# A change to a kernel

A Trainium2 kernel in raw Bass. Each change is traced through the code before it is run; then its result is given, and at the end why.

## The inputs

From the reference program:

~~~python
D_MODEL = 2048
BATCH = 1
SEQ = 512
DEPTH = 1
CHUNK = 64
N_MIXERS = 2
EPS = 1e-6
SSM_EXPAND = 2
D_INNER = SSM_EXPAND * D_MODEL
SSM_HEADDIM = 64
SSM_HEADS = D_INNER // SSM_HEADDIM
SSM_GROUPS = 8
SSM_HEADS_PER_GROUP = SSM_HEADS // SSM_GROUPS
SSM_STATE = 128
SSM_CONV = 4
SSD_CHUNK = CHUNK
CONV_DIM = D_INNER + 2 * SSM_GROUPS * SSM_STATE
SSM_IN = D_INNER + CONV_DIM + SSM_HEADS
DT_MIN = 1e-3
DT_MAX = 1e-1
POOL_EXPAND = 2
D_POOL = POOL_EXPAND * D_MODEL
POOL_WINDOWS = (2, 4, 8, 16)
POOL_GROUPS = len(POOL_WINDOWS)
POOL_GROUP_DIM = D_POOL // POOL_GROUPS
D_MIX = D_MODEL
D_RNN = D_MIX // 2
RNN_BLOCKS = 16
RNN_BLOCK = D_RNN // RNN_BLOCKS
CONV_WIDTH = 4
LRU_C = 8.0
MLA_HEADS = 8
QK_NOPE = 128
QK_ROPE = 64
V_HEAD = 128
D_ATT = MLA_HEADS * V_HEAD
Q_LORA = 512
KV_LORA = 512
ROPE_THETA = 10000.0
Q_BLOCK = 128
IN_SPLITS = (D_RNN, D_RNN, Q_LORA, KV_LORA, QK_ROPE, D_ATT)
D_IN = D_RNN + D_RNN + Q_LORA + KV_LORA + QK_ROPE + D_ATT
ADA_SCALE = 0.5
def setup_inputs(seed=0):
    out = dict(first_inputs(seed))
    for name, value in second_inputs(seed + 1).items():
        if name != "x":
            out[name + "_2"] = value
    return out
def setup_inputs(seed=0):
    import zlib
    import numpy as np
    out = dict(_drawn_inputs(seed))
    spreads = {}
    factors = {'ssm_conv_b': 5.634,
     'b_ada_2': 5.668,
     'conv_b_2': 8.0,
     'b_rg_a_2': 200.0,
     'b_rg_x_2': 64.0,
     'q_a_norm_2': 8.0,
     'w_uq_2': 3.723,
     'kv_a_norm_2': 8.0,
     'q_norm_nope_2': 8.0,
     'q_norm_rope_2': 8.0,
     'k_norm_nope_2': 8.0,
     'k_norm_rope_2': 8.0,
     'w_rg_a_2': 2.772}
    for name, (base, spread) in spreads.items():
        noise = np.random.default_rng([zlib.crc32(name.encode()), seed]).standard_normal(out[name].shape)
        drawn = base * np.exp(spread * noise) if base else spread * noise
        out[name] = __import__('jax').numpy.asarray(drawn.astype(out[name].dtype))
    for name, factor in factors.items():
        out[name] = (out[name] * factor).astype(out[name].dtype)
    return out
~~~

## The kernel

This version passes the check below. Parts that the changes do not touch are left out, as marked.

~~~python
from contextlib import ExitStack
import numpy as np
import concourse.bass as bass
from concourse import mybir
F32 = mybir.dt.float32
F32R = mybir.dt.float32r
I32 = mybir.dt.int32
ALU = mybir.AluOpType
ACT = mybir.ActivationFunctionType
AX_X = mybir.AxisListType.X
P = 128
SEQ = 512
NT = SEQ // P
D = 2048
KB = D // P
# ... lines 16 to 28 left out
RING = 4
UKT = 4
UCOL = 256
UNIT = UKT * UCOL
UPP = KB // UKT
PANELS = 5
GU = PANELS * UPP
DT_UNITS = KB // UKT
ADA = 3 * D
ADA_COLS = ADA // GROUPS
ROW_CONV_W = (0, 48, 128, 176)
ROW_LN, ROW_QA, ROW_KVA = 96, 112, 116
ROW_NORM = 224
# ... lines 42 to 47 left out
NOPE, ROPE, VH = 128, 64, 128
QH = NOPE + ROPE
PAIRS = ATT_HEADS // 2
LORA_KB = 4
COL_QKV, COL_KR, COL_GA = 2048, 3072, 3136
LRU_C = 8.0
SM_SCALE = float(QH) ** -0.5
SERIES_TO = 0.25
NEG = -1.0e30
TKT, TCOL = 2, 512
# ... lines 58 to 61 left out
OUT_PANELS = D // TCOL
# ... lines 63 to 65 left out
U_RNN = U_OUT1 + OUT_PANELS * OUT1_UPP
# ... lines 67 to 69 left out
U_KR = U_GA + GA_PANELS * UPP
U_PAIR = U_KR + DT_UNITS
# ... lines 72 to 83 left out
        self.eng, self.sem, self.n, self.base = eng, sem, 0, 0
    def done(self, instruction):
        instruction.then_inc(self.sem, 1)
        self.n += 1
    def wait(self, behind=0):
        self.eng.wait_ge(self.sem, self.base + (self.n - behind))
# ... lines 90 to 98 left out
def build_program(nc, x, ln_g, final_g, ssm_w_in, ssm_conv_w, ssm_conv_b, ssm_dt_bias, ssm_a_log, ssm_d,
# ... lines 100 to 103 left out
    with ctx:
        sem_names = {}
        def sem(name):
            assert name not in sem_names
            sem_names[name] = ctx.enter_context(nc.semaphore(name))
            return sem_names[name]
        def sb(name, shape, dt=F32, scope=ctx):
            return scope.enter_context(nc.sbuf_tensor(name, shape, dt))
# ... lines 112 to 114 left out
        ada_part = nc.dram_tensor("ada_part", (P, ADA), F32).ap()
        ps = ctx.enter_context(nc.psum_tensor("ps", [P, 8, 512], F32))
# ... lines 117 to 119 left out
        ident = sb("ident", [P, P])
        ones = sb("ones", [P, P])
        cols = sb("cols", [P, 4 * P])
        ysq = sb("ysq", [P, SEQ])
        small = sb("small", [P, 64])
        yrs, x1ss, x1rs = small[:, 0:4], small[:, 4:8], small[:, 8:12]
        rsq, rskv, krs = small[:, 12:16], small[:, 16:20], small[:, 20:24]
        shc, scc = small[:, 24:40], small[:, 40:56]
# ... lines 128 to 193 left out
        qkvc = sb("qkvc", [P, 2 * LORA_KB, SEQ], F32, scope2)
        scope_f = ExitStack()
        gr = sb("gr", [P, RNN_BLOCKS, SEQ], F32, scope_f)
        h_hi = sb("h_hi", [P, KB, SEQ], F32R, scope_f)
        h_lo = sb("h_lo", [P, KB, SEQ], F32R, scope_f)
# ... lines 199 to 205 left out
        q_tok = sb("q_tok", [P, NT, 2, QH], F32, scope_a)
        kv_tok = sb("kv_tok", [P, NT, 2, NOPE + VH], F32, scope_a)
        sqt = sb("sqt", [P, NT, 2, QH], F32, scope_a)
        prob = sb("prob", [P, 2, SEQ], F32, scope_a)
        pt = sb("pt", [P, NT, SEQ], F32, scope_a)
        qt = sb("qt", [P, 2, SEQ], F32, scope_a)
        kt = sb("kt", [P, 2, SEQ], F32, scope_a)
        qpt = sb("qpt", [P, SEQ], F32, scope_a)
        kpt = sb("kpt", [P, SEQ], F32, scope_a)
        vt = sb("vt", [P, NT, 2, VH], F32, scope_a)
        qpe = sb("qpe", [P, NT, 2, ROPE], F32, scope_a)
# ... lines 217 to 219 left out
        gain_c = sb("gain_c", [P, 2], F32, scope_a)
# ... lines 221 to 227 left out
        y2_lo = sb("y2_lo", [P, KB, SEQ], F32R, scope_z)
        xo = sb("xo", [P, NT, TCOL], F32, scope_z)
        oo = sb("oo", [P, NT, TCOL], F32, scope_z)
        scope_z.close()
        scope2.close()
        scope_e = ExitStack()
        x1t = sb("x1t", [P, NT, D], F32, scope_e)
# ... lines 235 to 242 stand in the diff
        invf = sb("invf", [P, ROPE // 2], F32, scope_e2)
        ra = [ysq[:, i * P:(i + 1) * P].rearrange("p (t n) -> p t n", t=NT) for i in range(3)]
        le = [ysq[:, 3 * P + i * RNN_BLOCKS:3 * P + (i + 1) * RNN_BLOCKS] for i in range(4)]
        scope_e2.close()
# ... lines 247 to 262 left out
        unit_used = sem("unit_used")
# ... lines 264 to 315 left out
        x1g_squared = sem("x1g_squared")
        x1_summed = sem("x1_summed")
# ... lines 318 to 324 stand in the diff
        ada_cols_ready = sem("ada_cols_ready")
        xh_ready = sem("xh_ready")
        h_turned = sem("h_turned")
        h_mod_ready = sem("h_mod_ready")
        h_hi_ready = sem("h_hi_ready")
# ... lines 330 to 347 left out
        mask_ready = sem("mask_ready")
# ... lines 349 to 351 left out
        kr_squared = sem("kr_squared")
        latent_squared = sem("latent_squared")
        latent_summed = sem("latent_summed")
        latent_var_ready = sem("latent_var_ready")
        latent_std_ready = sem("latent_std_ready")
        c_hi_ready = sem("c_hi_ready")
        c_lo_ready = sem("c_lo_ready")
        kpe_ready = sem("kpe_ready")
        kpe_turned = sem("kpe_turned")
        kpt_ready = sem("kpt_ready")
        q_read = sem("q_read")
        kv_read = sem("kv_read")
# ... lines 364 to 370 left out
        pe_turned = sem("pe_turned")
        qk_ready = sem("qk_ready")
        v_ready = sem("v_ready")
# ... lines 374 to 377 left out
        prob_turned = sem("prob_turned")
        pt_ready = sem("pt_ready")
        head_summed = sem("head_summed")
# ... lines 381 to 387 left out
        z_bank_freed = sem("z_bank_freed")
# ... lines 389 to 409 left out
        def _(sp):
# ... lines 411 to 438 left out
            def body(g, prev, cur):
                if not cur:
                    return
                for u in range(GU):
# ... lines 443 to 458 left out
                    for to, rows_, at, n in loads:
                        sp.dma_start(to, rows_[:, :, bass.ds(at, n)]).then_inc(raw_landed[s], 16)
# ... lines 461 to 470 left out
            def load(unit, slot, view, src):
                sp.wait_ge(lo_ready, unit)
# ... lines 473 to 494 left out
            def load_x1(i):
# ... lines 496 to 501 left out
                sp.dma_start(x1p[:], x_tok[:, :, bass.ds(at, TCOL)]).then_inc(x_in_landed, 16)
# ... lines 503 to 515 left out
            sp.sem_inc(x1_free, 16)
# ... lines 517 to 523 left out
            def load_panel(i, unit, col):
                at = col if isinstance(col, int) else sp.snap(col)
                for u in range(UPP):
                    n = unit + u - RING + 1
                    load(n if isinstance(n, int) else sp.snap(n), u % RING, unit_ap(w_raw, u % RING),
                         w2_rows[:, u * UKT:(u + 1) * UKT, bass.ds(at, UCOL)])
            load_panel(0, U_RNN, 0)
            sp.wait_ge(unit_used, U_RNN - OUT1_UPP // 2)
            sp.wait_ge(x1_free, 16 * OUT_PANELS)
# ... lines 533 to 547 stand in the diff
                load_panel(i, i * UPP + U_RNN, i * UCOL)
            with sp.Fori(0, QKV_PANELS) as i:
                load_panel(i, i * UPP + U_QKV, i * UCOL + COL_QKV)
            with sp.Fori(0, GA_PANELS) as i:
                load_panel(i, i * UPP + U_GA, i * UCOL + COL_GA)
# ... lines 553 to 572 left out
            def out2_rest(i):
# ... lines 574 to 577 left out
                sp.dma_start(xo[:], x1_tok[:, :, bass.ds(at, TCOL)]).then_inc(xo_landed, 16)
                out2_units(i, range(RING, OUT2_UPP))
            out2_units(0, range(RING))
            sp.wait_ge(unit_used, U_OUT2)
            sp.wait_ge(head_read, ATT_HEADS)
            sp.sem_inc(xo_free, 1)
# ... lines 584 to 588 left out
        def _(pool):
# ... lines 590 to 606 left out
            pool.sem_inc(consts_made, 1)
# ... lines 608 to 616 left out
            pool.sem_inc(yt_free, 1)
            def body(g, prev, cur):
# ... lines 619 to 627 left out
                if cur:
                    pool.wait_ge(ada_used, g * KB + KB)
                    pool.dma_start(columns(ada_part, g * ADA_COLS, ADA_COLS), ada_acc[:]).then_inc(ada_stored, 16)
                if prev:
# ... lines 632 to 646 left out
                    pool.sem_inc(yt_free, 1)
            walk(pool, body, st, 2 * GB)
            pool.wait_ge(h_lo_ready, KB)
# ... lines 650 to 652 left out
            pool.sem_inc(gates_free, 1)
# ... lines 654 to 660 left out
            pool.wait_ge(unit_used, U_PAIR)
            pool.wait_ge(rnn_done, RNN_BLOCKS)
            for k, gain in enumerate((q_norm_nope_2, k_norm_nope_2)):
                pool.dma_start(gain_c[:, k:k + 1], gain[0].rearrange("(c o) -> c o", o=1)).then_inc(gains_landed, 16)
# ... lines 665 to 696 left out
        def _(act):
# ... lines 698 to 708 left out
            def hi(g, u):
# ... lines 710 to 714 left out
                else:
                    ahead = u // GU
                    n = u % GU
                    act.wait_ge(raw_landed[s], (g * 7 + 7 * ahead + 1 + 2 + n // RING + n // (3 * UPP)) * 16)
                    act.wait_ge(unit_used, before - RING + 1)
                    n = UNIT
                nc.scalar.activation(w_hi[:, s, 0:n], w_raw[:, s, 0:n], ACT.Copy).then_inc(hi_ready, 1)
            for u in range(DT_UNITS):
                hi(None, u)
            for kb in range(KB):
                act.wait_ge(x_turned, kb + 1)
                nc.scalar.activation(hn_hi[:, kb, :], ps[:, kb % 8, :], ACT.Copy,
                                     scale=cols[:, ROW_LN + kb:ROW_LN + kb + 1]).then_inc(hn_hi_ready, 1)
# ... lines 728 to 736 left out
            def take_raw(g, j):
                act.wait_ge(unit_used, g * GU + (j + 1) * UPP + DT_UNITS)
# ... lines 739 to 751 left out
            def z_tanh(g, j):
                act.wait_ge(unit_used, g * GU + (4 + j) * UPP + DT_UNITS)
# ... lines 754 to 785 left out
            def split_hi(unit, slot, landed):
                act.wait_ge(raw_landed[slot], landed * 16)
                act.wait_ge(unit_used, unit - RING + 1)
                nc.scalar.activation(w_hi[:, slot, :], w_raw[:, slot, :], ACT.Copy).then_inc(hi_ready, 1)
# ... lines 790 to 792 left out
            def y_hi(j):
                for b in (2 * j, 2 * j + 1):
                    if b % 2 == 0:
                        act.wait_ge(y_in_landed[j % 2], 16 * (j // 2 + 1))
                    if b == 0:
                        act.wait_ge(unit_used, U_OUT1)
                    nc.scalar.activation(y_block(b, 0), y_in[:, j % 2, b % 2, :], ACT.Copy,
                                         scale=cols[:, ROW_NORM + b:ROW_NORM + b + 1]).then_inc(y_hi_ready, 1)
# ... lines 801 to 804 left out
            nc.scalar.activation(gz[:], yt[:], ACT.Square).then_inc(y_squared, 1)
# ... lines 806 to 812 left out
            def x1_squares(i):
# ... lines 814 to 822 left out
                act.dma_start(x1_tok[:, :, bass.ds(i * TCOL, TCOL)], x1p[:]).then_inc(x1_free, 16)
# ... lines 824 to 834 left out
                x1_squares(i)
            for n, r in ((1, x1rs), (2, x1rr)):
# ... lines 837 to 852 stand in the diff
            for k in range(2):
                nc.scalar.activation(rope_t[:, k, :, :], ra[1 - k][:], ACT.Sin).then_inc(rope_ready, 1)
            act.wait_ge(h_turned, KB)
            def panels(part, unit, count, dst, lru=None):
                fb = part * 8
                with act.Fori(0, count) as i:
                    for u in range(UPP):
                        if u == UPP - 1:
                            act.wait_ge(f_bank_done, i + (part * 4 + 1))
                            nc.scalar.activation(dst[:, bass.ds(i * 2, 1), :], ps[:, 0:1, :], ACT.Copy
                                                 ).then_inc(f_bank_freed, 1)
                            act.wait_ge(unit_used, i * UPP + (unit + UPP))
                            nc.scalar.activation(dst[:, bass.ds(i * 2 + 1, 1), :], ps[:, 1:2, :], ACT.Copy
                                                 ).then_inc(f_bank_freed, 1)
                            if lru is not None:
                                act.wait_ge(var_ready, i + (lru + 1))
# ... lines 869 to 873 left out
                        if u == 1:
                            act.wait_ge(gates_summed, i + (lru + 1))
# ... lines 876 to 878 left out
                            nc.scalar.activation(lt[3][:], gr[:, bass.ds(j, 1), :].rearrange("p o n -> p (o n)"),
                                                 ACT.Tanh, scale=0.5).then_inc(gates_ready, 1)
                        if u == 2:
                            act.wait_ge(logs_ready, i + (lru + 1))
                            nc.scalar.activation(lt[0][:], lt[1][:], ACT.Exp)
                            nc.scalar.activation(lt[4][:], lt[4][:], ACT.Exp).then_inc(decays_ready, 1)
            panels(0, U_RNN, 4, xr)
            panels(1, U_RNN + 16, 4, gr)
            panels(2, U_QKV, 4, qkvc, 0)
            panels(3, U_GA, 4, ga, 4)
            for u in range(RING):
# ... lines 890 to 904 stand in the diff
            nc.scalar.activation(small[:, 12:24], small[:, 12:24], ACT.Sqrt).then_inc(latent_std_ready, 1)
            act.wait_ge(gains_landed, 64)
# ... lines 907 to 919 stand in the diff
                        act.wait_ge(v_ready, g)
                        nc.scalar.activation(gth[:], ga[:, bass.ds(gp * 2, 2), :], ACT.Tanh, scale=0.5
                                             ).then_inc(ga_tanh_ready, 1)
                    if prev:
                        n = (k % 4 + 1) * P
                        act.wait_ge(max_ready, gp * 8 + k + 1)
                        if k >= 2:
                            act.wait_ge(prob_turned, gp * 8 + k - 1)
                        nc.scalar.activation(prob[:, k % 2, 0:n], ps[:, 4 + k % 2, 0:n], ACT.Exp,
                                             bias=sm[:, 1, k:k + 1], scale=SM_SCALE,
                                             accum_out=sm[:, 2, k:k + 1]).then_inc(exp_ready, 1)
                    if cur and k == 2:
                        act.wait_ge(q_read, g + 1)
                        nc.scalar.activation(sqt[:], q_tok[:], ACT.Square).then_inc(sq_ready, 1)
                    if cur and k == 4:
                        act.wait_ge(kv_read, g + 1)
                        act.wait_ge(q_reduced, g + 1)
                        nc.scalar.activation(sqt[:, :, :, 0:NOPE], kv_tok[:, :, :, 0:NOPE], ACT.Square
                                             ).then_inc(sq_ready, 1)
                    if cur and k == 5:
                        act.wait_ge(nrm_ready, g + 1)
                        nc.scalar.activation(nrm[:], nrm[:], ACT.Sqrt).then_inc(nrm_std_ready, 1)
# ... lines 942 to 948 stand in the diff
            with act.Fori(1, PAIRS) as g:
                pair(g, True, True)
            pair(PAIRS, True, False)
            act.wait_ge(head_read, ATT_HEADS)
            act.wait_ge(unit_used, U_OUT2)
            for b in range(KB):
                src = xr[:, b, :] if b < 8 else ga[:, b - 8, :]
                nc.scalar.activation(y2_hi[:, b, :], src, ACT.Copy).then_inc(y2_hi_ready, 1)
            def out2_panel(i, last):
# ... lines 958 to 962 left out
                act.dma_start(out_tok[:, :, bass.ds(i * TCOL, TCOL)], oo[:]).then_inc(out_stored, 16)
# ... lines 964 to 968 left out
        def _(dve):
# ... lines 970 to 997 left out
            def lo(g, u):
                s = u % RING
                n = UKT * HEADS if g is None else UNIT
                dve.wait_ge(hi_ready, u + 1 if g is None else g * GU + u + DT_UNITS + 1)
# ... lines 1002 to 1006 left out
            dve.wait_ge(unit_used, DT_UNITS)
# ... lines 1008 to 1054 left out
            def ada_rows(g, k):
                dve.wait_ge(ada_landed[k % 2], (g * (KB // 2) + k // 2 + 1) * 16)
# ... lines 1057 to 1062 left out
                dve.wait_ge(ada_used, g * KB + k)
                ins = nc.vector.scalar_tensor_tensor(ada_acc[:], ada_raw[:, k % 2, :], silu_c[:, k:k + 1],
                                                     ada_acc[:], ALU.mult, ALU.add)
                ins.then_inc(ada_used, 1)
# ... lines 1067 to 1095 left out
            def chunk_prepare(gp, c):
# ... lines 1097 to 1102 left out
                for r in range(HPG):
                    ins = nc.vector.tensor_scalar(seg[:, r, :], csb[:, s, r, :], cs[:, r:r + 1], 0.0,
# ... lines 1105 to 1139 left out
            def chunk_skip(gp, c):
# ... lines 1141 to 1143 left out
                for b in range(GB):
                    ins = nc.vector.scalar_tensor_tensor(
# ... lines 1146 to 1194 left out
            def split_lo(unit, slot):
                dve.wait_ge(hi_ready, unit + 1)
                nc.vector.tensor_tensor(w_lo[:, slot, :], w_raw[:, slot, :], w_hi[:, slot, :].bitcast(F32),
                                        ALU.subtract).then_inc(lo_ready, 1)
# ... lines 1199 to 1222 left out
            def x1_panel(i):
                dve.wait_ge(x_in_landed, i * 16 + 16)
                for t in range(NT):
                    if t < NT - 1:
                        dve.wait_ge(d_bank_done, i * (NT - 1) + t + 1)
                    else:
                        dve.wait_ge(unit_used, i * OUT1_UPP + (U_OUT1 + OUT1_UPP))
# ... lines 1230 to 1232 left out
                    dve.sem_inc(d_bank_freed, 1)
# ... lines 1234 to 1240 left out
            def x1_sum(i):
                dve.wait_ge(x1g_squared, i * NT + NT)
                for k, s_ in enumerate((x1ss, x1gs)):
                    part = x1_part[:, k, :]
                    if isinstance(i, int):
                        ins = nc.vector.tensor_copy(s_, part)
                    else:
                        ins = nc.vector.tensor_tensor(s_, s_, part, ALU.add)
                ins.then_inc(x1_summed, 1)
# ... lines 1250 to 1264 left out
            mean_eps(x1rs, x1ss, D).then_inc(x1_mean_ready, 1)
# ... lines 1266 to 1272 left out
            mean_eps(x1rr, x1rr, D).then_inc(x1_mean_ready, 1)
# ... lines 1274 to 1285 left out
            dve.wait_ge(ada_reduced, 2)
            nc.vector.tensor_tensor(shc, ps[:, 4, 0:KB], cols[:, ROW_SHIFT_B:ROW_SHIFT_B + KB], ALU.add)
            nc.vector.scalar_tensor_tensor(scc, ps[:, 5, 0:KB], 1.0, cols[:, ROW_SCALE_B:ROW_SCALE_B + KB],
                                           ALU.add, ALU.add).then_inc(ada_cols_ready, 1)
# ... lines 1290 to 1297 stand in the diff
            for j in range(D // 512):
                at = slice(j * 512, (j + 1) * 512)
                ins = nc.vector.tensor_tensor(gateb[:, at], gateb[:, at], ps[:, j, :], ALU.add)
            st.done(ins)
            st.wait()
            dve.sem_inc(f_bank_freed, 2)
# ... lines 1304 to 1355 left out
            def panels(unit, count, lru=None):
                with dve.Fori(0, count) as i:
                    if lru is not None:
                        st.enter(i + 1, LRU_STEPS)
                        j = i + lru
                        n = i + (lru + 1)
                        xb = xr[:, bass.ds(j, 1), :].rearrange("p o n -> p (o n)")
                        gb = gr[:, bass.ds(j, 1), :].rearrange("p o n -> p (o n)")
# ... lines 1364 to 1373 stand in the diff
            def lru_conv(xb, j):
                st.done(nc.vector.tensor_copy(lc[:], lconst[:, :, bass.ds(j, 1)].rearrange("p k o -> p (k o)")))
                st.wait()
                st.done(nc.vector.tensor_scalar(lt[0][:], xb, lc[:, 3:4], lc[:, 4:5], ALU.mult, ALU.add))
                for k in (2, 1, 0):
                    off = TAPS - 1 - k
                    st.wait()
                    ins = nc.vector.scalar_tensor_tensor(lt[0][:, off:], xb[:, 0:SEQ - off], lc[:, k:k + 1],
# ... lines 1382 to 1384 left out
                ins.then_inc(xc_ready, 1)
# ... lines 1386 to 1419 left out
            dve.wait_ge(unit_used, U_PAIR)
            nc.vector.tensor_copy(kpt[0:ROPE, :], ps[0:ROPE, 0, :]).then_inc(kr_taken, 1)
            for b in range(2 * LORA_KB):
                dve.wait_ge(c_hi_ready, b + 1)
                at = ROW_QA + b
                nc.vector.scalar_tensor_tensor(c_lo[:, b, :], qkvc[:, b, :], cols[:, at:at + 1],
                                               c_hi[:, b, :].bitcast(F32), ALU.mult, ALU.subtract
                                               ).then_inc(c_lo_ready, 1)
# ... lines 1428 to 1434 left out
            dve.wait_ge(latent_summed, 2)
            st.done(mean_eps(small[:, 12:20], ps[:, 4, 0:8], 4 * P))
            st.wait()
            dve.sem_inc(latent_var_ready, 1)
            dve.wait_ge(latent_std_ready, 1)
            st.done(nc.vector.reciprocal(small[:, 12:24], small[:, 12:24]))
            st.wait()
            def rotate(dst, src, shape):
                cos, sin = (rope_t[:, k, :, :] for k in range(2))
                temps = [a[:] for a in rt]
                if len(shape) == 3:
                    temps = [a[:, :, 0, :] for a in rt]
# ... lines 1447 to 1461 left out
            st.wait()
            st.done(nc.vector.tensor_tensor(kr_tok[:], kr_tok[:],
# ... lines 1464 to 1480 stand in the diff
                        st.done(nc.vector.tensor_reduce(sm[:, 0, k:k + 1], ps[:, 4 + k % 2, 0:n], AX_X, ALU.max))
                        st.wait()
                        nc.vector.tensor_scalar(sm[:, 1, k:k + 1], sm[:, 0, k:k + 1], -SM_SCALE, None, ALU.mult
                                                ).then_inc(max_ready, 1)
                    if prev and 1 <= k < 9:
# ... lines 1486 to 1488 left out
                        st.done(nc.vector.reciprocal(sm[:, 3, j:j + 1], sm[:, 2, j:j + 1]))
                        st.wait()
                        nc.vector.tensor_scalar(prob[:, j % 2, 0:n], prob[:, j % 2, 0:n], sm[:, 3, j:j + 1], None,
# ... lines 1492 to 1506 stand in the diff
                        nc.vector.tensor_reduce(nrm[:, 1, :, :], sqt[:, :, :, NOPE:], AX_X, ALU.add
                                                ).then_inc(q_reduced, 1)
# ... lines 1509 to 1516 left out
                    if cur and k == 6:
                        dve.wait_ge(nrm_std_ready, g + 1)
                        nc.vector.reciprocal(nrm[:], nrm[:]).then_inc(nope_normed, 1)
                        dve.wait_ge(nope_normed, g * 2 + 1)
                        for k_, a in ((0, q_tok), (2, kv_tok)):
                            v_ = a[:, :, :, 0:NOPE].rearrange("p t h n -> p (t h) n")
                            ins = nc.vector.tensor_tensor(
                                v_, v_, nrm[:, k_, :, :].rearrange("p t h -> p (t h)").unsqueeze(2).broadcast_to(
                                    [P, 2 * NT, NOPE]), ALU.mult)
                        ins.then_inc(nope_normed, 1)
                if prev:
                    head_out(gp, 1)
                if cur:
                    dve.wait_ge(kv_read, g + 1)
                    nc.vector.tensor_copy(vt[:], kv_tok[:, :, :, NOPE:]).then_inc(v_ready, 1)
            def head_out(gp, h):
                dve.wait_ge(head_summed, gp * 2 + h + 1)
                nc.vector.scalar_tensor_tensor(ga[:, bass.ds(gp * 2 + h, 1), :].rearrange("p o n -> p (o n)"),
# ... lines 1535 to 1551 stand in the diff
                for u in range(OUT2_UPP):
                    if u == OUT2_UPP - 1:
                        dve.wait_ge(xo_landed, i * 16 + 16)
                        dve.wait_ge(out_stored, i * 16 + 16)
                        for t in range(NT):
                            if t < NT - 1:
                                dve.wait_ge(z_bank_done, i * (NT - 1) + t + 1)
                            else:
                                dve.wait_ge(unit_used, i * OUT2_UPP + (U_OUT2 + OUT2_UPP))
                            nc.vector.tensor_tensor(oo[:, t, :], ps[:, t, :], gateb[:, bass.ds(i * TCOL, TCOL)],
                                                    ALU.mult).then_inc(z_bank_freed, 1)
                        dve.wait_ge(z_bank_freed, i * NT + 2 * NT)
                        for t in range(NT):
                            ins = nc.vector.scalar_tensor_tensor(oo[:, t, :], xo[:, t, :], x1rs[:, t:t + 1],
                                                                 oo[:, t, :], ALU.mult, ALU.add)
                        ins.then_inc(o_ready, 1)
                        dve.wait_ge(o_ready, i + 1)
                        dve.sem_inc(xo_free, 1)
# ... lines 1570 to 1575 left out
        def _(pe):
# ... lines 1577 to 1598 left out
            for u in range(DT_UNITS):
                pe.wait_ge(lo_ready, u + 1)
                if u == 0:
                    pe.wait_ge(hn_lo_ready, KB)
# ... lines 1603 to 1606 left out
                mm.then_inc(unit_used, 1)
# ... lines 1608 to 1623 left out
            def project(g, u):
# ... lines 1625 to 1639 left out
                mm.then_inc(unit_used, 1)
# ... lines 1641 to 1687 left out
            def tok_unit(unit_wait, slot, n, lhs, kb0, first, last, freed=None, done=None):
# ... lines 1689 to 1699 left out
                mm.then_inc(unit_used, 1)
# ... lines 1701 to 1709 left out
            for u in range(Y_HALF // TKT, OUT1_UPP):
                if u == Y_HALF // TKT + 1:
                    pe.wait_ge(yt_free, GROUPS)
                    pe.wait_ge(y_squared, 1)
                    for t in range(NT):
                        at = slice(t * P, (t + 1) * P)
                        for k in range(GB + 1):
                            mm = nc.tensor.matmul(ps[:, 4, t:t + 1], gz[:, k, at] if k < GB else ysq[:, at],
                                                  ones[:, 0:1], start=k == 0, stop=k == GB)
                    mm.then_inc(ysq_summed, 1)
                out1_unit(0, u)
            with pe.Fori(1, OUT_PANELS) as i:
# ... lines 1722 to 1736 stand in the diff
            for kb in range(KB):
                pe.wait_ge(xh_ready, (kb // 4 + 1) * NT)
                if kb >= 4:
                    pe.wait_ge(h_mod_ready, kb - 3)
                for t in range(NT):
                    mm = nc.tensor.transpose(ps[:, 4 + kb % 4, t * P:(t + 1) * P], xh[:, t, kb * P:(kb + 1) * P],
                                             ident[:])
                mm.then_inc(h_turned, 1)
            def panels(part, unit, count, lru=None):
                with pe.Fori(0, count) as i:
                    for u in range(UPP):
                        pe.wait_ge(lo_ready, i * UPP + (unit + u + 1))
                        if part == 0:
                            pe.wait_ge(h_lo_ready, (u + 1) * UKT)
                        for n in range(2):
                            if u == 0:
                                pe.wait_ge(f_bank_freed, i * 2 + (part * 8 + n + 1))
# ... lines 1754 to 1760 left out
                        mm.then_inc(unit_used, 1)
                        if lru is not None and u == 1:
                            j = i + (lru + 1)
                            pe.wait_ge(xc_ready, j)
                            pe.wait_ge(wblk_landed, i * 64 + (lru + 1) * 64)
# ... lines 1766 to 1774 left out
            for u in range(DT_UNITS):
                pe.wait_ge(lo_ready, U_KR + u + 1)
                for k in range(UKT):
                    kb = u * UKT + k
                    w = [unit_ap(r, u, ROPE)[:, k, :] for r in (w_hi, w_lo)]
                    mm = three(ps[0:ROPE, 0, :], *w, h_hi[:, kb, :], h_lo[:, kb, :], kb == 0, kb == KB - 1)
                mm.then_inc(unit_used, 1)
            pe.wait_ge(kr_taken, 1)
            for t in range(NT):
# ... lines 1784 to 1805 stand in the diff
                at = slice(qb * P, n)
                out_ = ps[:, 4 + k % 2, 0:n]
                if k >= 2:
                    pe.wait_ge(exp_ready, gp * 8 + k - 1)
                nc.tensor.matmul(out_, qt[:, h, at], kt[:, h, 0:n], start=True, stop=False)
                rows = slice(h * ROPE, (h + 1) * ROPE)
                nc.tensor.matmul(out_, qpt[rows, at], kpt[rows, 0:n], start=False, stop=False)
                nc.tensor.matmul(ps[:, 4 + k % 2, qb * P:n], ident[:], maskn[:], start=False, stop=True
                                 ).then_inc(scored, 1)
            def turn_prob(gp, j):
                qb = j % 4
                pe.wait_ge(prob_ready, gp * 8 + j + 1)
                if j:
                    pe.wait_ge(pt_ready, gp * 8 + j)
# ... lines 1820 to 1822 left out
                mm.then_inc(prob_turned, 1)
            def head_sum(gp, h):
                pe.wait_ge(pt_ready, gp * 8 + 4 * h + 4)
                if h:
                    pe.wait_ge(head_read, gp * 2 + 1)
                for kb in range(NT):
                    mm = nc.tensor.matmul(ps[:, 7, kb * P:], vt[:, kb, h, :], pt[:, kb, kb * P:],
                                          start=kb == 0, stop=kb == NT - 1)
# ... lines 1831 to 1839 stand in the diff
                        if k == 2:
                            pe.wait_ge(q_read, g + 1)
                        if k < 2:
                            tok_unit(g * 4 + (U_PAIR + k + 1), k, 2 * QH, blocks((c_hi, c_lo)), half * TKT, half == 0, half == 1)
# ... lines 1844 to 1852 stand in the diff
                if cur:
                    pe.wait_ge(nope_normed, g * 2 + 2)
                    for h in range(2):
                        for t in range(NT):
                            at = slice(t * P, (t + 1) * P)
                            nc.tensor.transpose(ps[:, h, at], q_tok[:, t, h, 0:NOPE], ident[:])
# ... lines 1859 to 1862 left out
                if cur:
                    pe.wait_ge(rope_turned, g + 1)
                    if prev:
                        pe.wait_ge(exp_ready, g * 8)
                    for t in range(NT):
                        mm = nc.tensor.transpose(ps[:, 4, t * P:(t + 1) * P],
# ... lines 1869 to 1874 stand in the diff
            with pe.Fori(0, OUT_PANELS) as i:
                for u in range(OUT2_UPP):
                    pe.wait_ge(y2_lo_ready, (u + 1) * TKT)
                    tok_unit(i * OUT2_UPP + (U_OUT2 + u + 1), u % RING, TCOL, blocks((y2_hi, y2_lo)), u * TKT,
                             u == 0, u == OUT2_UPP - 1,
                             lambda t: pe.wait_ge(z_bank_freed, i * NT + t + 1), z_bank_done)
# ... lines 1881 to 1897 left out
~~~

## The check

Each version is built for the chip and then run in the instruction-level simulator with its race detector on. The run must end, and the outputs must be finite and agree with the reference within bounds. A version can fail by a data race, a semaphore race, a deadlock, NaN or inf, wrong values, a read of memory that it has not written, or a refusal by the build. The simulator fills memory that was never written with NaN and refuses most reads of bytes that still belong to an earlier tile.

## Change 1, to the kernel above

~~~diff
--- before.py
+++ after.py
@@ -235,8 +235,9 @@
         xh = sb("xh", [P, NT, D], F32, scope_e)
         scope_e.close()
         scope_e2 = ExitStack()
-        sb("under_e2", [P, 2 * NT * D + 2 * KB * SEQ], F32, scope_e2)
-        adab = sb("adab", [P, D], F32, scope_e2)
+        sb("under_ada", [P, 2 * NT * D + 2 * KB * SEQ - ADA], F32, scope_e2)
+        ada_in = sb("ada_in", [P, ADA], F32, scope_e2)
+        h_mod = sb("h_mod", [P, 4, SEQ], F32, scope_e2)
         sb("under_x1p", [P, NT * TCOL], F32, scope_e2)
         rt_i = sb("rt_i", [P, NT], I32, scope_e2)
         rt_f = sb("rt_f", [P, NT], F32, scope_e2)
@@ -318,7 +319,7 @@
         x1_mean_ready = sem("x1_mean_ready")
         x1_std_ready = sem("x1_std_ready")
         x1t_landed = sem("x1t_landed")
-        adab_landed = sem("adab_landed")
+        ada_in_landed = sem("ada_in_landed")
         gateb_landed = sem("gateb_landed")
         rope_in_landed = sem("rope_in_landed")
         ada_reduced = sem("ada_reduced")
@@ -533,15 +534,14 @@
             for t in range(NT):
                 sp.dma_start(x1t[:, t, 0:D - TCOL], x1_rows[t * P:(t + 1) * P, 0:D - TCOL]
                              ).then_inc(x1t_landed, 16)
-            sp.wait_ge(unit_used, U_RNN)
+            sp.wait_ge(unit_used, U_RNN - 2)
             sp.wait_ge(ada_stored, 16 * GROUPS)
-            sp.dma_start(adab[:], ada_part[:, 0:D]).then_inc(adab_landed, 16)
+            for k in range(3):
+                sp.dma_start(ada_in[:, k * D:(k + 1) * D], ada_part[:, k * D:(k + 1) * D]
+                             ).then_inc(ada_in_landed, 16)
             sp.dma_start(rt_i[:], positions_2[0].rearrange("(t p) -> p t", p=P),
                          allow_slow_non_contiguous=True).then_inc(rope_in_landed, 16)
             sp.dma_start(invf[:], inv_freq.partition_broadcast(P)).then_inc(rope_in_landed, 16)
-            for k in (1, 2):
-                sp.wait_ge(ada_reduced, k)
-                sp.dma_start(adab[:], ada_part[:, k * D:(k + 1) * D]).then_inc(adab_landed, 16)
             sp.wait_ge(x1g_ready, NT * OUT_PANELS)
             sp.dma_start(gateb[:], b_ada_2[0, 2 * D:].partition_broadcast(P)).then_inc(gateb_landed, 16)
             with sp.Fori(1, RNN_PANELS) as i:
@@ -837,16 +837,14 @@
                 act.wait_ge(x1_mean_ready, n)
                 nc.scalar.activation(r, r, ACT.Sqrt).then_inc(x1_std_ready, 1)
             act.wait_ge(ada_cols_ready, 1)
-            act.wait_ge(ada_reduced, 3)
             for kb in range(KB):
                 act.wait_ge(h_turned, kb + 1)
                 if kb >= 4:
                     act.wait_ge(h_lo_ready, kb - 3)
-                at = slice(kb % 4 * SEQ, (kb % 4 + 1) * SEQ)
-                nc.scalar.activation(adab[:, at], ps[:, 4 + kb % 4, :], ACT.Identity, bias=shc[:, kb:kb + 1],
+                nc.scalar.activation(h_mod[:, kb % 4, :], ps[:, 4 + kb % 4, :], ACT.Identity, bias=shc[:, kb:kb + 1],
                                      scale=scc[:, kb:kb + 1]).then_inc(h_mod_ready, 1)
                 act.wait_ge(h_mod_ready, kb + 1)
-                nc.scalar.activation(h_hi[:, kb, :], adab[:, at], ACT.Copy).then_inc(h_hi_ready, 1)
+                nc.scalar.activation(h_hi[:, kb, :], h_mod[:, kb % 4, :], ACT.Copy).then_inc(h_hi_ready, 1)
             act.wait_ge(lru_abs_ready, 1)
             nc.scalar.activation(le[1][:], le[1][:], ACT.Exp, scale=-1.0).then_inc(lru_exp_ready, 1)
             act.wait_ge(angles_ready, 1)
@@ -890,15 +888,12 @@
                 split_hi(U_PAIR + u, u, landed_before(U_PAIR) + 1)
             act.wait_ge(rnn_done, RNN_BLOCKS)
             act.wait_ge(unit_used, U_PAIR)
-            for part in range(2):
-                if part:
-                    act.wait_ge(latent_summed, 1)
-                nc.scalar.activation(pt[:], qkvc[:, part * 4:part * 4 + 4, :], ACT.Square
-                                     ).then_inc(latent_squared, 1)
             for b in range(2 * LORA_KB):
                 at = ROW_QA + b
                 nc.scalar.activation(c_hi[:, b, :], qkvc[:, b, :], ACT.Copy, scale=cols[:, at:at + 1]
                                      ).then_inc(c_hi_ready, 1)
+            for part, to in enumerate((pt[:], kv_tok[:].rearrange("p t h n -> p t (h n)"))):
+                nc.scalar.activation(to, qkvc[:, part * 4:part * 4 + 4, :], ACT.Square).then_inc(latent_squared, 1)
             act.wait_ge(kr_ready, 1)
             nc.scalar.activation(sqt[:, :, 0, 0:ROPE], kr_tok[:], ACT.Square).then_inc(kr_squared, 1)
             act.wait_ge(latent_var_ready, 1)
@@ -907,13 +902,13 @@
             def pair(g, prev, cur):
                 gp = g - 1
                 for k in range(8):
-                    if cur and k in (2, 4):
-                        to, n, r = (q_tok, 2 * QH, rsq) if k == 2 else (kv_tok, TCOL, rskv)
-                        act.wait_ge(unit_used, g * 4 + (U_PAIR + k))
+                    if cur and k in (1, 3):
+                        to, n, r = (q_tok, 2 * QH, rsq) if k == 1 else (kv_tok, TCOL, rskv)
+                        act.wait_ge(unit_used, g * 4 + (U_PAIR + k + 1))
                         for t in range(NT):
                             ins = nc.scalar.activation(to[:, t, :, :].rearrange("p h n -> p (h n)"), ps[:, t, 0:n],
                                                        ACT.Copy, scale=r[:, t:t + 1])
-                        ins.then_inc(q_read if k == 2 else kv_read, 1)
+                        ins.then_inc(q_read if k == 1 else kv_read, 1)
                     if cur and k < 4:
                         split_hi(g * 4 + (U_PAIR + RING + k), k, g + (landed_before(U_PAIR) + 2))
                     if prev and k == 0:
@@ -942,7 +937,7 @@
                 if cur:
                     act.wait_ge(pair_turned, g + 1)
                     nc.scalar.activation(qt[:], ps[:, 0:2, :], ACT.Copy, scale=gain_c[:, 0:1])
-                    nc.scalar.activation(kt[:], ps[:, 2:4, :], ACT.Copy, scale=gain_c[:, 1:2])
+                    nc.scalar.activation(kt[:], ps[:, 2:4, :], ACT.Copy, scale=gain_c[:, 1:2]).then_inc(qk_ready, 1)
                     act.wait_ge(pe_turned, g + 2)
                     nc.scalar.activation(qpt[:], ps[:, 4, :], ACT.Copy).then_inc(qk_ready, 1)
             pair(0, False, True)
@@ -1290,8 +1285,9 @@
             dve.wait_ge(x1_free, 16 * (OUT_PANELS + 1))
             for kb in range(KB):
                 dve.wait_ge(h_hi_ready, kb + 1)
-                at = slice(kb % 4 * SEQ, (kb % 4 + 1) * SEQ)
-                nc.vector.tensor_tensor(h_lo[:, kb, :], adab[:, at], h_hi[:, kb, :].bitcast(F32),
+                if kb == 4:
+                    dve.wait_ge(ada_reduced, 3)
+                nc.vector.tensor_tensor(h_lo[:, kb, :], h_mod[:, kb % 4, :], h_hi[:, kb, :].bitcast(F32),
                                         ALU.subtract).then_inc(h_lo_ready, 1)
             dve.wait_ge(ada_reduced, 3)
             dve.wait_ge(gateb_landed, 32)
@@ -1364,10 +1360,10 @@
                     for u in range(UPP):
                         if lru is not None and u == 3:
                             lru_tail(xb, gb, n)
-                        split_lo(i * UPP + (unit + RING + u), u)
                         if lru is not None and u == 0:
                             lru_conv(xb, j)
-                        if lru is not None and u == 2:
+                        split_lo(i * UPP + (unit + RING + u), u)
+                        if lru is not None and u == 1:
                             lru_logs(gb, n)
                 if lru is not None:
                     st.leave(count, LRU_STEPS)
@@ -1464,17 +1460,24 @@
                                             gain_b[:, ROPE:].unsqueeze(1).broadcast_to([P, NT, ROPE]), ALU.mult))
             st.wait()
             rotate([qpe[:, :, 0, :], qpe[:, :, 1, :]], kr_tok[:], [P, NT, ROPE // 2]).then_inc(kpe_ready, 1)
-            dve.wait_ge(kpe_turned, 1)
-            nc.vector.tensor_copy(kpt[:], ps[:, 5, :]).then_inc(kpt_ready, 1)
             def pair(g, prev, cur):
                 gp = g - 1
                 for k in range(11):
                     if cur and k < 4:
                         split_lo(g * 4 + (U_PAIR + RING + k), k)
-                    if prev and k == 1:
+                    if prev and k == 4:
                         dve.wait_ge(ga_tanh_ready, g)
                         st.done(nc.vector.scalar_tensor_tensor(gth[:], gth[:], 1.0, ga[:, bass.ds(gp * 2, 2), :],
                                                                ALU.add, ALU.mult))
+                    if prev and k >= 3:
+                        j = k - 3
+                        qb = j % 4
+                        if j == NT:
+                            dve.wait_ge(head_summed, gp * 2 + 1)
+                        dve.wait_ge(prob_turned, gp * 8 + j + 1)
+                        nc.vector.tensor_copy(pt[:, 0:qb + 1, qb * P:(qb + 1) * P],
+                                              ps[:, 6, 0:(qb + 1) * P].rearrange("p (k q) -> p k q", q=P)
+                                              ).then_inc(pt_ready, 1)
                     if prev and k < 8:
                         n = (k % 4 + 1) * P
                         dve.wait_ge(scored, gp * 8 + k + 1)
@@ -1492,15 +1495,6 @@
                                                 ALU.mult).then_inc(prob_ready, 1)
                     if prev and k == 8:
                         head_out(gp, 0)
-                    if prev and k >= 3:
-                        j = k - 3
-                        qb = j % 4
-                        if j == NT:
-                            dve.wait_ge(head_summed, gp * 2 + 1)
-                        dve.wait_ge(prob_turned, gp * 8 + j + 1)
-                        nc.vector.tensor_copy(pt[:, 0:qb + 1, qb * P:(qb + 1) * P],
-                                              ps[:, 6, 0:(qb + 1) * P].rearrange("p (k q) -> p k q", q=P)
-                                              ).then_inc(pt_ready, 1)
                     if cur and k == 4:
                         dve.wait_ge(sq_ready, g * 2 + 1)
                         st.done(nc.vector.tensor_reduce(nrm[:, 0, :, :], sqt[:, :, :, 0:NOPE], AX_X, ALU.add))
@@ -1535,17 +1529,19 @@
                                                ps[:, 7, :], 0.5, gth[:, h, :], ALU.mult, ALU.mult
                                                ).then_inc(head_read, 1)
             pair(0, False, True)
+            dve.wait_ge(kpe_turned, 1)
+            nc.vector.tensor_copy(kpt[:], ps[:, 5, :]).then_inc(kpt_ready, 1)
             with dve.Fori(1, PAIRS) as g:
                 st.enter(g, PAIR_STEPS)
                 pair(g, True, True)
             st.leave(PAIRS - 1, PAIR_STEPS)
             pair(PAIRS, True, False)
+            dve.sem_inc(z_bank_freed, NT)
             for b in range(KB):
                 src = xr[:, b, :] if b < 8 else ga[:, b - 8, :]
                 dve.wait_ge(y2_hi_ready, b + 1)
                 nc.vector.tensor_tensor(y2_lo[:, b, :], src, y2_hi[:, b, :].bitcast(F32), ALU.subtract
                                         ).then_inc(y2_lo_ready, 1)
-            dve.sem_inc(z_bank_freed, NT)
             dve.wait_ge(y2_lo_ready, KB)
             dve.sem_inc(out_stored, 16)
             def out2_panel(i, last):
@@ -1722,15 +1718,16 @@
                 for u in range(OUT1_UPP):
                     out1_unit(i, u)
             for k in range(3):
-                pe.wait_ge(adab_landed, 16 * (k + 1))
+                pe.wait_ge(ada_in_landed, 16 * (k + 1))
                 if k < 2:
                     for b in range(KB):
-                        mm = nc.tensor.matmul(ps[:, 4 + k, b:b + 1], adab[:, b * P:(b + 1) * P], ones[:, 0:1],
+                        mm = nc.tensor.matmul(ps[:, 4 + k, b:b + 1], ada_in[:, k * D + b * P:k * D + (b + 1) * P],
+                                              ones[:, 0:1],
                                               start=True, stop=True)
                 else:
                     pe.wait_ge(d_bank_freed, NT * (OUT_PANELS + 1))
                     for j in range(D // 512):
-                        mm = nc.tensor.matmul(ps[:, j, :], ones[:], adab[:, j * 512:(j + 1) * 512],
+                        mm = nc.tensor.matmul(ps[:, j, :], ones[:], ada_in[:, 2 * D + j * 512:2 * D + (j + 1) * 512],
                                               start=True, stop=True)
                 mm.then_inc(ada_reduced, 1)
             pe.wait_ge(ada_cols_ready, 1)
@@ -1784,22 +1781,23 @@
                 mm = nc.tensor.transpose(ps[:, 6, t * ROPE:(t + 1) * ROPE], kpt[0:ROPE, t * P:(t + 1) * P],
                                          ident[0:ROPE, 0:ROPE])
             mm.then_inc(kr_turned, 1)
-            for part in range(2):
-                pe.wait_ge(latent_squared, part + 1)
+            pe.wait_ge(c_lo_ready, 2 * LORA_KB)
+            def sum_latents():
+                for part, sq in enumerate((pt[:], kv_tok[:].rearrange("p t h n -> p t (h n)"))):
+                    pe.wait_ge(latent_squared, part + 1)
+                    for t in range(NT):
+                        for b in range(LORA_KB):
+                            mm = nc.tensor.matmul(ps[:, 4, part * NT + t:part * NT + t + 1],
+                                                  sq[:, b, t * P:(t + 1) * P], ones[:, 0:1],
+                                                  start=b == 0, stop=b == LORA_KB - 1)
+                    mm.then_inc(latent_summed, 1)
+            def turn_kpe():
+                pe.wait_ge(kpe_ready, 1)
                 for t in range(NT):
-                    for b in range(LORA_KB):
-                        mm = nc.tensor.matmul(ps[:, 4, part * NT + t:part * NT + t + 1], pt[:, b, t * P:(t + 1) * P],
-                                              ones[:, 0:1], start=b == 0, stop=b == LORA_KB - 1)
-                mm.then_inc(latent_summed, 1)
-            pe.wait_ge(kpe_ready, 1)
-            for t in range(NT):
-                mm = nc.tensor.transpose(ps[:, 5, t * P:(t + 1) * P], qpe[:, t, :, :].rearrange("p h n -> p (h n)"),
-                                         ident[:])
-            mm.then_inc(kpe_turned, 1)
-            pe.sem_inc(pe_turned, 1)
-            pe.wait_ge(kpt_ready, 1)
-            pe.wait_ge(c_lo_ready, 2 * LORA_KB)
-            pe.wait_ge(mask_ready, 1)
+                    mm = nc.tensor.transpose(ps[:, 5, t * P:(t + 1) * P],
+                                             qpe[:, t, :, :].rearrange("p h n -> p (h n)"), ident[:])
+                mm.then_inc(kpe_turned, 1)
+                pe.sem_inc(pe_turned, 1)
             def score(gp, k):
                 h, qb = divmod(k, NT)
                 n = (qb + 1) * P
@@ -1831,9 +1829,8 @@
                 mm.then_inc(head_summed, 1)
             def pair(g, prev, cur):
                 gp = g - 1
-                if prev:
-                    pe.wait_ge(qk_ready, g)
-                    pe.wait_ge(v_ready, g)
+                if prev and cur:
+                    pe.wait_ge(qk_ready, 2 * g - 1)
                 for k in range(10):
                     if cur and k < 4:
                         half = k % 2
@@ -1844,9 +1841,16 @@
                         else:
                             tok_unit(g * 4 + (U_PAIR + k + 1), k, TCOL, blocks((c_hi, c_lo)), LORA_KB + half * TKT,
                                      half == 0, half == 1)
+                    if not prev and k == 0:
+                        sum_latents()
+                    if not prev and k == 3:
+                        turn_kpe()
+                    if prev and k == 0:
+                        pe.wait_ge(qk_ready, 2 * g)
+                        pe.wait_ge(v_ready, g)
                     if prev and k < 8:
                         score(gp, k)
-                    if prev and k == 7:
+                    if prev and k == 6:
                         head_sum(gp, 0)
                     if prev and k >= 2:
                         turn_prob(gp, k - 2)
@@ -1869,6 +1873,8 @@
                                                  qpe[:, t, :, :].rearrange("p h n -> p (h n)"), ident[:])
                     mm.then_inc(pe_turned, 1)
             pair(0, False, True)
+            pe.wait_ge(kpt_ready, 1)
+            pe.wait_ge(mask_ready, 1)
             with pe.Fori(1, PAIRS) as g:
                 pair(g, True, True)
             pair(PAIRS, True, False)
~~~

### Trace

1. Hunks in order.
 - Tiles: `adab` goes. `ada_in` [P, 6144] ends where `adab` began, and `h_mod` [P,4,512] takes `adab`'s 2048 elements.
 - Semaphores: `adab_landed` becomes `ada_in_landed`.
 - SP: the gate drops from `U_RNN` to `U_RNN - 2`. Three loads go out back to back, and the `ada_reduced` waits between them are gone.
 - ACT: writes `h_mod`, no longer waits on `ada_reduced`; latent squares go to `pt` and `kv_tok` after `c_hi`; `q_read`/`kv_read` move to k=1,3; `kt` also increments `qk_ready`.
 - DVE: wait at kb==4; `lru_conv` before `split_lo`, `lru_logs` at u==1; `pt` copy earlier; `gth` at k==4; the `kpe_turned` wait and `kpt` copy after `pair(0)`; `sem_inc(z_bank_freed, NT)` earlier.
 - PE: reads `ada_in`; `sum_latents`/`turn_kpe` inside pair 0; `qk_ready` at 2g-1 and 2g; `head_sum(gp, 0)` at k==6.

2. Space. The old layout had 32768 elements and then 2048. The new one has 32768-6144, 6144 and 4*512=2048, so the sum is unchanged and `under_x1p` stays put. `ada_in` covers elements 26624 to 32767.

3. Does `h_lo` overwrite `ada_in` too soon? The old padding, 2*NT*D + 2*KB*SEQ, suggests `h_lo` as its last 8192 elements. That puts `h_lo` at 24576 and `ada_in` over `h_lo` blocks 4 to 15. Blocks 0 to 3 end at 26624. `if kb == 4: dve.wait_ge(ada_reduced, 3)` holds the first overlapping write until PE has read all three parts. PE does those reads before its h transposes, so no cycle forms.

4. What held those bytes during the out1 panels? The new gate lets the load start with two units, blocks 28 to 31, unread. The definition of `y_block` is left out, so whether those blocks lie at 26624 and above cannot be settled here. It stays an open data-race possibility.

5. Do the three loads have sound completion waits? SP runs, with nothing between trips, `sp.dma_start(ada_in[:, k * D:...]).then_inc(ada_in_landed, 16)` for k=0,1,2. PE runs `pe.wait_ge(ada_in_landed, 16 * (k + 1))`, so it waits for 16, 32 and 48.
 The Trainium skill, on why a DMA increments by 16, says each transfer's engines post their +1 independently. It says two DMAs in flight on one semaphore can satisfy a wait for the first with early completions of the second. These are 128-partition transfers, so each uses 16 engines.
 Example: engine 3 is late with load 0 while engines 0 and 1 have posted both load 0 and load 1. The count is then 15+2=17, and the wait for 16 passes with load 0's share on engine 3 still missing.
 PE then reads `ada_in[:, b * P:...]` for k=0 too early. The wait for 32 has the same defect. Only 48 is exact, since no further increment exists.
 In the removed code `sp.wait_ge(ada_reduced, k)` stood before load k, so at most one load was outstanding. No new line replaces it. Being on one SP queue does not help, because the skill says completion is not FIFO per issuing engine. This is a wait that different increments can meet.

6. `h_mod` reuse: ACT at kb>=4 waits `h_lo_ready` kb-3, so block kb-4 has been subtracted before the slot is rewritten. It closes.

7. Latents. `kv_tok` is 4*2*256=2048 per partition, viewed [4,512], which matches. ACT has waited `unit_used` U_PAIR before writing it. ACT overwrites it at pair 0, k=3, after `latent_var_ready`, which DVE gives after `latent_summed` 2, so PE's reads are complete. PE's unit 0 runs before `sum_latents` and needs `c_lo_ready` 8. ACT now makes all of `c_hi` before squaring. No cycle.

8. `qk_ready`: each pair gives two increments, `kt` then `qpt`, both from ACT, which is strict FIFO. At g=1 PE waits 1 before writing banks 0 to 3, then 2 before the score in bank 4. At g=PAIRS only the wait for 2*PAIRS is left. Sound.

9. Pair g=1 order. PE k=0: unit 0, score 0. PE k=1: unit 1, score 1; neither needs exp. ACT k=1 waits two units and gives `q_read`; PE k=2 then takes it. ACT k=3 waits the fourth unit. PE's k=2 `turn_prob(gp, 0)` needs DVE k=1, which needs only ACT's k=0 exp and k=1 split. No deadlock.
 `head_sum(gp, 0)` at PE k=6 needs `pt_ready` gp*8+4. DVE gives that at k=6 before its own `scored` wait, from `turn_prob(gp, 3)` at PE k=5. DVE k=7 copies j=4 after `head_summed`. It closes.

10. What protects `qpe` after the `kpe_turned` wait moved? DVE formerly waited `kpe_turned` before pair 0. Now pair 0 runs first, and any reuse of `qpe` there may rest on `pe.sem_inc(pe_turned, 1)`. That is a separate instruction after the transposes, whereas `kpe_turned` is attached to the last one.
 The skill's PSUM page says an increment on a trailing sequencer instruction is not a completion signal. The pair's rotation of q into `qpe` and its wait are in left-out lines, so this is a second hazard, probable rather than shown.

11. LRU: `lru_logs` at u==1 needs the gates ACT makes at its u==1, after PE's u==1. DVE owes nothing later to either, given `lru_conv` at u==0. No cycle in the printed lines. `z_bank_freed` earlier: PE still waits `y2_lo_ready` per unit, and ACT's reads of banks 0 to 3 were covered by `qk_ready` 2*PAIRS.

12. Weighing. Step 5 rests wholly on printed lines and is met before the attention part. The three outstanding loads exist on every schedule, so a checker of semaphores should object at the first wait for 16. Steps 4 and 10 point to data races, but each rests on a hidden line. The forecast is a semaphore race on `ada_in_landed`. A pass would require the simulator to treat DMAs of one queue as finishing in order.

Verdict before the run: it fails with a semaphore race (chance of passing: 20 in 100).

### Result

The version failed with a semaphore race.

~~~text
SemaphoreRace: PE (I-6954) waits for semaphore $183 ada_in_landed >= 16, which can be met by SP (I-731) (incremented it to 16) and also by SP (I-733) (incremented it to 48): on hardware the wait may pass after either.
~~~

## Trying a fix

Step 5 found this fault: PE's wait for `ada_in_landed` >= 16 can be met by SP I-731 or, at 48, SP I-733. One wait for 48 counts all three loads and keeps them back to back. Step 10's separate, likely hazard is mended too: PE waits for `kpe_turned` before incrementing `pe_turned`.

~~~diff
--- before.py
+++ after.py
@@ -1718,6 +1718,6 @@
                 for u in range(OUT1_UPP):
                     out1_unit(i, u)
+            pe.wait_ge(ada_in_landed, 16 * 3)
             for k in range(3):
-                pe.wait_ge(ada_in_landed, 16 * (k + 1))
                 if k < 2:
                     for b in range(KB):
@@ -1798,4 +1798,5 @@
                                              qpe[:, t, :, :].rearrange("p h n -> p (h n)"), ident[:])
                 mm.then_inc(kpe_turned, 1)
+                pe.wait_ge(kpe_turned, 1)
                 pe.sem_inc(pe_turned, 1)
             def score(gp, k):
~~~

Three loads give 48 in all, so no smaller set of increments can meet the new wait, and no load waits on PE, so no cycle appears. The wait for `kpe_turned` follows the transposes that increment it and cannot block. No space or semaphore is added. The early gate `U_RNN - 2`, the moved `qk_ready` counts and the left-out use of `pe_turned` may still hide a second fault; the printed lines favour a pass. Chance of passing: 74 in 100.

The patched version failed with a data race.

~~~text
RaceCondition: Single-core race (core 0)
READ(small) without proper synchronization with prior op WRITE(small) which is DVE instruction #1803, but this READ is only synchronized with DVE instructions through #1802.
Prior Instruction I-4130 : DVE Reciprocal wait:S[latent_std_ready]>=1 out=[dt.float32@small_set+12:[[64, 128], [1, 12]]] in=[dt.float32@small_set+12:[[64, 128], [1, 12]]]  update:S[dve_step]++1
Current Instruction I-2250 : ACT Activation wait:S[unit_used]>=298 out=[dt.float32@q_tok_set:[[1536, 128], [1, 384]]] in=[dt.float32@ps_set:[[4096, 128], [1, 384]], 0, dt.float32@small_set+12:[[64, 128], [1, 1]], 0] func=ActivationFunctionType.Copy 
~~~

### A second try, on top of the first

The first fault is gone: `ada_in_landed` is no longer named, and a fault it hid now shows. DVE's reciprocal I-4130, DVE instruction #1803, writes 12 columns of `small` from 12. ACT's I-2250 reads column 12 (`rsq`) for `q_tok`, ordered only through #1802; its wait `unit_used` >= 298 does not help. Change 1 set this off: PE formerly waited for `kpe_ready`, which follows the reciprocal, before pair 0's units. Now it runs units 0 and 1 first and waits in `turn_kpe` at k=3. `latent_std_ready` orders the reciprocal after ACT, not ACT's read after it. A repair must order ACT's reads of `rsq` and `rskv` after the reciprocal. An ACT wait for `kpe_ready` before pair 0 covers both and leaves PE's new order.

~~~diff
--- before.py
+++ after.py
@@ -941,4 +941,5 @@
                     act.wait_ge(pe_turned, g + 2)
                     nc.scalar.activation(qpt[:], ps[:, 4, :], ACT.Copy).then_inc(qk_ready, 1)
+            act.wait_ge(kpe_ready, 1)
             pair(0, False, True)
             with act.Fori(1, PAIRS) as g:
~~~

DVE increments `kpe_ready` after the reciprocal and the rotation, so ACT's reads come after both. On the printed lines DVE needs only PE's `sum_latents` and ACT's square root to get there, and both precede anything the new wait holds back, so no cycle forms. No count or tile changes. The remaining risk is later in the pairs, where copies and waits moved among left-out lines and the run had not yet arrived. Chance of passing: 79 in 100.

The patched version passed the check.

The pass confirms that both reported faults are gone; the patched version was not run on a chip. The wait for `kpe_ready` cures the race but adds order: ACT needs the reciprocal only, yet pair 0 on ACT now also waits for the rotation, and so, through `q_read`, do PE's units 2 and 3. PE gives up its early start on part 0.

"DVE needs only PE's `sum_latents` and ACT's square root" is false: it also waits `c_hi_ready`, an ACT step ahead of the new wait, so no cycle follows. In the first try "no load waits on PE" is false: `sp.wait_ge(unit_used, U_RNN - 2)` waits for PE's units. PE gives those before its wait for 48, so no cycle follows there either. The wait for `kpe_turned` guessed at left-out lines and was never tested alone.

## Why change 1 failed

The DMA page of the Trainium skill decides the first fault: up to 16 engines post their +1 independently, and completion is not FIFO per issuing engine. Before the change `sp.wait_ge(ada_reduced, k)` kept each later load behind PE's use of the one before. The wait for 32 had the same defect by the code.

For the second fault the rule is that a reader must wait on something that follows the write. Progress of a third engine counts only if that engine is itself ordered after the write.

A chip could be harmed by the first: the same page reports stale partitions measured on trn2 from this arithmetic. This kernel was not run on one.

The trace in hindsight. The forecast was right about the semaphore race, and step 5 decided it.

Step 9 is false in "which needs only ACT's k=0 exp and k=1 split": DVE at k=1 also waits `scored` at gp*8+2, given by PE's score 1. PE issues that before `turn_prob(gp, 0)`, so no deadlock follows.

Step 7 missed a read: ACT's `scale=r[:, t:t + 1]` in pair 0. It followed the order of `kv_tok` and the latent sums but not that of `small`, and the first try's run reported this as a data race. `turn_kpe` follows unit 3, so in change 1 none of pair 0's four units on PE waits for the reciprocal.

Steps 4 and 10 rested on left-out lines. The patched version keeps the early gate `U_RNN - 2`, and the check raised nothing there. It waits for `kpe_turned` before `pe.sem_inc(pe_turned, 1)`, so its pass does not show whether step 10's hazard was real.

To carry over. When a change issues several DMAs on one semaphore back to back and drops the waits between them, check every consumer wait below the full total: only the count that needs all of them shows that a given one has landed. When a change moves a wait later on one engine, check also which reads on other engines were ordered only through it.
